# A change to a kernel

A Trainium2 kernel in raw Bass. Each change is traced through the code before it is run; then its result is given, and at the end why.

## The inputs

From the reference program:

~~~python
D_MODEL = 1024
BATCH = 1
SEQ = 256
DEPTH = 1
GRID_W = 64
CTX_LEN = 256
MLA_HEADS = 8
MLA_Q_RANK = 256
MLA_KV_RANK = 256
MLA_NOPE = 64
MLA_ROPE = 32
MLA_V = 64
MLA_SCALE = (MLA_NOPE + MLA_ROPE) ** -0.5
Q_BLOCK = 128
RET_HEADS = 4
RET_DK = 128
RET_DV = 128
RET_CHUNK = 128
D_FF = 2816
CONV_WIDTH = 3
ROPE_BASE = 10000.0
EPS = 1e-6
MLA_WIDTH = MLA_HEADS * MLA_V
RET_WIDTH = RET_HEADS * RET_DV
MIX_WIDTH = MLA_WIDTH + RET_WIDTH
IN_SIZES = (MLA_Q_RANK, MLA_KV_RANK, MLA_ROPE, RET_HEADS * RET_DK, RET_HEADS * RET_DK, RET_WIDTH, RET_WIDTH)
IN_SPLITS = tuple(int(v) for v in np.cumsum(IN_SIZES)[:-1])
IN_COLS = int(sum(IN_SIZES))
DEPTH_2 = 2
N_A_LAYERS = DEPTH_2 // 2
N_B_LAYERS = DEPTH_2 - N_A_LAYERS
CHUNK = 128
GMLP_WIDTH = 2 * D_MODEL
GMLP_GROUPS = 16
GMLP_GROUP_DIM = GMLP_WIDTH // GMLP_GROUPS
N_HEADS = 16
HEAD_DIM = D_MODEL // N_HEADS
FFN_HIDDEN = -(-8 * D_MODEL // (3 * 256)) * 256
_drawn_inputs = setup_inputs
def setup_inputs(seed=0):
    out = dict(first_inputs(seed))
    for name, value in second_inputs(seed + 1).items():
        if name != "x":
            out[name + "_2"] = value
    return out
def setup_inputs(seed=0):
    import zlib
    import numpy as np
    out = dict(_drawn_inputs(seed))
    spreads = {}
    factors = {'g_norm1': 8.0,
     'g_q': 8.0,
     'w_uq': 2.672,
     'g_kv': 8.0,
     'g_ret': 8.0,
     'g_norm2': 8.0,
     'conv_b': 8.0,
     'g_final': 2.728,
     'ada_b_2': 2.688,
     'pre_mix_g_2': 3.007,
     'post_ffn_g_2': 2.966,
     'a_b_in_2': 64.0,
     'a_ln_g_2': 56.347,
     'a_ln_b_2': 64.0,
     'kv_ada_b_2': 8.0,
     'kv_norm_g_2': 4.241,
     'k_norm_g_2': 8.0,
     'b_q_norm_g_2': 7.738,
     'post_mix_g_2': 5.688,
     'a_b_s_2': 7.993}
    for name, (base, spread) in spreads.items():
        noise = np.random.default_rng([zlib.crc32(name.encode()), seed]).standard_normal(out[name].shape)
        drawn = base * np.exp(spread * noise) if base else spread * noise
        out[name] = __import__('jax').numpy.asarray(drawn.astype(out[name].dtype))
    for name, factor in factors.items():
        out[name] = (out[name] * factor).astype(out[name].dtype)
    return out
~~~

## The kernel

This version passes the check below. Parts that the changes do not touch are left out, as marked.

~~~python
from contextlib import ExitStack
import numpy as np
import concourse.bass as bass
from concourse import mybir
ALU = mybir.AluOpType
ACT = mybir.ActivationFunctionType
AX = mybir.AxisListType
F32 = mybir.dt.float32
F32R = mybir.dt.float32r
P = 128
TOK = 256
NT = TOK // P
D = 1024
KD = D // P
EPS = 1e-6
# ... lines 16 to 21 left out
NFF = FF // P
# ... lines 23 to 28 left out
UNIT = 2048
RAW = 4
HALF = 512
CONST_PARTS = [("ident", 128), ("ones", 128), ("tri", 128), ("neg", 128), ("cos_r", 128),
               ("sin_r", 128), ("cos_m", 32), ("sin_m", 32), ("diff", 512)]
CONST_AT = {}
# ... lines 35 to 52 left out
    half = ROPE // 2
# ... lines 54 to 67 left out
COL = {}
# ... lines 69 to 75 left out
CKV = 544
# ... lines 77 to 87 left out
W_HOME = 2
def split_no(u):
    return u if u < W_HOME else u - 1 if u < W_UQ else u - 1 - len(DIRECT)
N_X, N_CTX, N_RET, N_FF0, N_MIX1, N_FF1, N_KV, N_MIX2, N_FOX, N_FF2 = range(10)
GROUPS = [
# ... lines 93 to 114 left out
EX_COLS = {"shift_scale": (0, 16), "gate_shift": (8, 16), "scale_gate": (0, 8)}
# ... lines 116 to 122 left out
R_X, R_CTX, R_C, R_RET, R_FF0, R_FIN, R_MIX1, R_LN, R_PM1, R_FF1, R_PF1, R_KV, R_KH, R_QH, R_PM2, R_FF2, R_PF2 = range(17)
R_W = [2, 2, 6, 8, 4, 4, 4, 2, 4, 4, 4, 4, 32, 32, 4, 4, 4]
R_AT = [sum(R_W[:r]) for r in range(len(R_W) + 1)]
SQ_N = [2, 2, 6, 0, 3, 3, 3, 0, 3, 3, 3, 3, 0, 0, 3, 3, 3]
SQ_BASE = [sum(SQ_N[:r]) for r in range(len(SQ_N) + 1)]
WHOLE = (R_C, R_RET, R_LN, R_KH, R_QH)
RT_N = [1 if r in WHOLE and r != R_RET else 2 for r in range(17)]
MS_STEP = {R_C: 1, R_RET: 2, R_LN: 4, R_KH: 5, R_QH: 6}
RT_BASE = [sum(RT_N[:r]) for r in range(len(RT_N) + 1)]
XN_N = [2, 0, 2, 3, 3, 3, 3, 0, 2, 3]
# ... lines 133 to 140 stand in the diff
        def sb(name, shape, dt=F32):
            return ctx.enter_context(nc.sbuf_tensor(name, shape, dt))
        def sem(name):
            return ctx.enter_context(nc.semaphore(name))
        con = sb("con", [P, CONST_W])
        col = sb("col", [P, 3 * P])
        raw = sb("raw", [P, RAW, UNIT])
        wh_at = nc.sbuf_base + (-nc.sbuf_base) % 32
        wh = sb("wh", [P, 2, UNIT], F32R)
        wl_at = nc.sbuf_base + (-nc.sbuf_base) % 32
        wl = sb("wl", [P, 2, UNIT], F32R)
        au = sb("au", [P, 2, UNIT])
        acc = sb("acc", [P, UNIT])
        x = sb("x", [P, NT, D])
        gate = sb("gate", [P, 2, D])
        postg = sb("postg", [P, D])
        hraw = sb("hraw", [P, 2, HALF])
# ... lines 158 to 165 stand in the diff
        ms = sb("ms", [P, 128])
        rt = sb("rt", [P, 128])
        rs = sb("rs", [P, 128])
        lg = sb("lg", [P, 4, 8])
        bns = sb("bns", [P, 8, 6])
        bna = sb("bna", [P, 8, 2])
        nmax = sb("nmax", [P, 32])
        psumr = sb("psumr", [P, 32])
        prec = sb("prec", [P, 32])
        credit = sb("credit", [P, 16])
        f_rows = sb("f_rows", [FH, TOK])
        bf = sb("bf", [P, FH])
# ... lines 178 to 181 left out
        ident_r = sb("ident_r", [P, P], F32R)
        neg_r = sb("neg_r", [P, P], F32R)
        KB = 1024
        sb("gap", [P, (864 - nc.sbuf_base) % KB // 4])
        h_at = nc.sbuf_base + (-nc.sbuf_base) % 32
        h_area = sb("h_area", [P, 16 * KB // 4])
        r_at = nc.sbuf_base + (-nc.sbuf_base) % 32
        r_area = sb("r_area", [P, 64 * KB // 4])
        def in_h(name, kb, shape, dt=F32):
            return nc.alloc_sbuf_tensor_at(name, shape, dt, offset=h_at + int(kb * KB))
        def in_r(name, kb, shape, dt=F32):
            return nc.alloc_sbuf_tensor_at(name, shape, dt, offset=r_at + int(kb * KB))
# ... lines 194 to 200 stand in the diff
                  + [in_r(f"mod1_b{k}", 32 + 4 * k, [P, 2 * HALF])[:, :] for k in range(4)]]
        w2_hi = in_r("w2_hi", 32, [P, 2 * CKV], F32R)
        w2_lo = in_r("w2_lo", 36.25, [P, 2 * CKV], F32R)
        ch = in_r("ch", 0, [P, KD, TOK], F32R)
        cl = in_r("cl", 8, [P, KD, TOK], F32R)
        cx = in_r("cx", 16, [P, NT, D])
        xn_c = in_r("xn_c", 24, [P, NT, D])
# ... lines 208 to 257 left out
        ps = ctx.enter_context(nc.psum_tensor("ps", [P, 8, HALF], F32))
        def const(name):
            at = CONST_AT[name]
            return con[:, at:at + dict(CONST_PARTS)[name]]
        ident, ones = const("ident"), const("ones")
# ... lines 263 to 268 left out
        def column(name, first=0, k=0):
            at = COL[(name, first)] + k
            return col[:, at:at + 1]
        def columns(name, k, n, first=0):
            at = COL[(name, first)] + k
            return col[:, at:at + n]
# ... lines 275 to 278 left out
        def bcast(ap, at, n):
            ap = ap.unsqueeze(at)
            shape = list(ap.shape)
            shape[at] = n
            return ap.broadcast_to(tuple(shape))
        in_c = sem("in_c")
# ... lines 285 to 294 stand in the diff
        in_x = sem("in_x")
        in_ctx = sem("in_ctx")
        in_small = sem("in_small")
        raw_loaded = [sem(f"raw_loaded{i}") for i in range(RAW)]
        au_loaded = [sem(f"au_loaded{i}") for i in range(2)]
        acc_zeroed = sem("acc_zeroed")
        acc_biased = sem("acc_biased")
        mod1_loaded = [[sem(f"mod1_loaded_{h}{k}") for k in range(KD)] for h in "ab"]
# ... lines 303 to 308 left out
        acc_step = sem("acc_step")
        ex_done = sem("ex_done")
        ex_taken = sem("ex_taken")
        cols_turned = sem("cols_turned")
        cols_ready = sem("cols_ready")
# ... lines 314 to 326 stand in the diff
        ms_ready = sem("ms_ready")
        rt_ready = sem("rt_ready")
        xn_ready = sem("xn_ready")
        x_ready = sem("x_ready")
# ... lines 331 to 422 left out
        for c0 in (CKV + 512, CKV + 1024, CKV, CKV + 1536):
# ... lines 424 to 455 left out
        for g in range(10):
            if g < 3:
                w, bias, c0 = a["w_ada"][0], a["b_ada"][0], g * 2048
            elif g < 6:
                w, bias, c0 = a["ada_w_2"][0], a["ada_b_2"][0], (g - 3) * 2048
            elif g == 6:
                w, bias, c0 = a["kv_ada_w_2"], a["kv_ada_b_2"], 0
            else:
                w, bias, c0 = a["ada_w_2"][1], a["ada_b_2"][1], (g - 7) * 2048
            ada.append((w[:, c0:c0 + 2048], bias[c0:c0 + 2048].rearrange("(r c) -> r c", r=1)))
        taken = []
        block = ctx.enter_context(nc.Block())
        @block.vector
        def _(dve):
            steps = [0]
            def link(ins):
                steps[0] += 1
                ins.then_inc(dve_step, 1)
                dve.wait_ge(dve_step, steps[0])
            def lo_part(u, s, i=None):
# ... lines 476 to 478 left out
                nc.vector.tensor_tensor(wl[:, s % 2, 0:n], raw[:, u % RAW, 0:n], wh[:, s % 2, 0:n].bitcast(F32),
                                        ALU.subtract).then_inc(lo_done, 1)
            def ada_part(v):
                g, k = v // 8, v % 8
                dve.wait_ge(au_loaded[v % 2], 16 * (v // 2 - 3))
                at = (16 if g > 2 else 0) + k
# ... lines 485 to 488 left out
                nc.vector.scalar_tensor_tensor(acc[:, :], au[:, v % 2, :], cs[:, at:at + 1], acc[:, :],
                                               ALU.mult, ALU.add).then_inc(acc_step, 1)
# ... lines 491 to 494 left out
            def extract_columns(g):
# ... lines 496 to 506 left out
                elif kind == "gate_shift":
                    nc.vector.tensor_copy(mod[:, n, 1, :], ps[:, ba, 0:8]).then_inc(ex_taken, 1)
# ... lines 509 to 528 left out
            def front_low(u):
# ... lines 530 to 535 left out
                nc.vector.tensor_tensor(wl[:, s % 2, D:], raw[:, u % RAW, D:], wh[:, s % 2, D:].bitcast(F32),
                                        ALU.subtract).then_inc(lo_done, 1)
# ... lines 538 to 543 left out
            def front_second(u):
                s = split_no(u)
                dve.wait_ge(hi_done, s + 1)
                nc.vector.tensor_tensor(wl[:, s % 2, D:], raw[:, u % RAW, D:], wh[:, s % 2, D:].bitcast(F32),
                                        ALU.subtract).then_inc(lo_done, 1)
                taken.append(("w", u))
            def take(u, front=False):
                if u >= N_UNITS:
                    return
                if front:
                    front_low(u)
                elif u not in DIRECT:
                    lo_part(u, split_no(u))
                taken.append(("w", u))
                if u in EXTRACT_AFTER:
                    extract(EXTRACT_AFTER[u])
                for v in ADA_AFTER.get(u, ()):
                    ada_part(v)
            def loop_ada_part(g, j, i):
# ... lines 563 to 565 left out
                nc.vector.scalar_tensor_tensor(acc[:, :], au[:, j, :], cs[:, bass.ds(16 + j + 2 * i, 1)], acc[:, :],
                                               ALU.mult, ALU.add).then_inc(acc_step, 1)
            def rstd(r, scale, src=None):
                c0, c1 = R_AT[r], R_AT[r + 1]
                nc.vector.tensor_scalar(ms[:, c0:c1], ss[:, c0:c1] if src is None else src, scale, EPS, ALU.mult,
                                        ALU.add).then_inc(ms_ready, 1)
# ... lines 572 to 585 left out
            def evac_low(n, lo, hi, pairs):
                for j in pairs:
                    k = 2 * j + 1
                    dve.wait_ge(turned, 4 * TURN_NO[n] + 2 * (j // 2) + 2)
                    dve.wait_ge(t_lo, 8 * n + max(k - 3, 0))
                    at = (j % 2) * TOK
                    nc.vector.tensor_scalar(hraw[:, 1, at:at + TOK], ps[:, TURN_BANKS[n][2 * (j // 2) + 1], at:at + TOK],
                                            mod[:, n, 0, k:k + 1], mod[:, n, 1, k:k + 1], ALU.mult, ALU.add)\
                        .then_inc(d_raw, 1)
                    for side in range(2):
                        kk = 2 * j + side
                        dve.wait_ge(t_hi, 8 * n + kk + 1)
                        nc.vector.tensor_tensor(lo[:, kk, :], hraw[:, side, at:at + TOK], hi[:, kk, :].bitcast(F32),
                                                ALU.subtract).then_inc(t_lo, 1)
# ... lines 600 to 602 left out
            def residual(t, parts, slot, ready, bank):
                for i, cc in enumerate(parts):
                    dve.wait_ge(*ready[i])
                    link(nc.vector.tensor_tensor(xn[:, t, cc], acc_part(t, cc, bank), gate[:, slot, cc], ALU.mult))
                    nc.vector.tensor_tensor(x[:, t, cc], x[:, t, cc], xn[:, t, cc], ALU.add).then_inc(x_ready, 1)
            def normed_residual(t, parts, slot, r, bank):
                for i, cc in enumerate(parts):
                    dve.wait_ge(sq_done, SQ_BASE[r] + 1 + t + i)
                    ins = nc.vector.tensor_tensor(xn[:, t, cc], acc_part(t, cc, bank), gate[:, slot, cc], ALU.mult)
                link(ins)
                row_rstd(r, t)
                for cc in parts:
                    nc.vector.scalar_tensor_tensor(x[:, t, cc], xn[:, t, cc], rs_of(r, t), x[:, t, cc], ALU.mult,
                                                   ALU.add).then_inc(x_ready, 1)
            def both_rows(place, last_unit, slot, r, x_base, bank=0):
                if r is None:
                    residual(0, whole, slot, ((acc_done, 2 * place + 1),), bank)
                    residual(1, halves, slot, ((acc_done, 2 * place + 2), (w_used, split_no(last_unit) + 1)), bank)
                else:
                    normed_residual(0, whole, slot, r, bank)
                    normed_residual(1, halves, slot, r, bank)
# ... lines 624 to 697 stand in the diff
            nc.vector.tensor_scalar(lg[:, 0, :], lg[:, 1, :], -1.0, None, ALU.mult)
            link(nc.vector.tensor_scalar(lg[:, 2, :], lg[:, 1, :], -float(TOK), None, ALU.mult))
            for h in range(RH):
                link(nc.vector.tensor_scalar(mask[:, h, 0:2, :], diff, lg[:, 1, 4 + h:5 + h], None, ALU.mult))
                nc.vector.scalar_tensor_tensor(mask[:, h, 0:2, :], diff, lg[:, 0, h:h + 1], mask[:, h, 0:2, :],
                                               ALU.mult, ALU.min).then_inc(arg_ready, 1)
            take(4)
# ... lines 705 to 739 left out
            for t in range(4):
# ... lines 741 to 745 left out
                nc.vector.tensor_copy(qk_st[:, t % 2, :, NOPE:QK], bcast(kpe[:, t, :], 1, MLA_H)).then_inc(k_full, 1)
# ... lines 747 to 766 left out
            for t in range(NT):
                nc.vector.tensor_tensor(o[:, t, 0:HALF].rearrange("p (h c) -> p h c", h=MLA_H),
                                        ps[:, t, :].rearrange("p (h c) -> p h c", h=MLA_H),
                                        bcast(prec[:, t:16:2], 2, MLA_V), ALU.mult).then_inc(o_ready, 1)
# ... lines 771 to 937 left out
            for b, (before, after) in enumerate((((62, 63), ()), ((64, 65), (66, 67)), ((68, 69), (70, 71)),
# ... lines 939 to 946 left out
                for q in range(2):
                    bias = bcast(bc[:, nb % 4, :].rearrange("p (g t) -> p g t", g=4)[:, 2 * q:2 * q + 2, :], 2, NT)
# ... lines 949 to 970 left out
            def head_sums(sq, r, done):
# ... lines 972 to 975 left out
                c0, c1 = R_AT[r], R_AT[r + 1]
                nc.vector.tensor_scalar(ms[:, c0:c1], ss[:, c0:c1], 1.0 / FD, EPS, ALU.mult,
                                        ALU.add).then_inc(ms_ready, 1)
# ... lines 979 to 986 left out
            for t in range(NT):
                c = R_AT[R_KH] + t * FH
                nc.vector.tensor_tensor(ka[:, t, :, 0:FD], k_st[:, t, :].rearrange("p (h c) -> p h c", h=FH),
                                        bcast(rs[:, c:c + FH], 2, FD), ALU.mult).then_inc(k_scaled, 1)
# ... lines 991 to 1002 left out
            nc.vector.tensor_scalar(e1, e1, 1.0, None, ALU.add).then_inc(f_pre, 1)
# ... lines 1004 to 1006 left out
            nc.vector.tensor_tensor(ls, mn, ln, ALU.subtract).then_inc(ls_ready, 1)
# ... lines 1008 to 1040 left out
            def fox_half(half):
# ... lines 1042 to 1044 left out
                for t in range(NT):
                    sums = prec[:, 16 * half + t:16 * half + 16:2]
# ... lines 1047 to 1086 left out
        def _(act):
            def hi_part(u, i=None):
                if u >= N_UNITS or u in DIRECT:
                    return
                s, n = split_no(u), width(u)
                more = 0 if i is None else 4 * i
                act.wait_ge(raw_loaded[u % RAW], 32 * (u // RAW + 1) + 8 * more)
                if s >= 2:
                    act.wait_ge(w_used, s - 1 + more)
                nc.scalar.activation(wh[:, s % 2, 0:n], raw[:, u % RAW, 0:n], ACT.Copy).then_inc(hi_done, 1)
            def front_high(u):
# ... lines 1098 to 1102 left out
                nc.scalar.activation(wh[:, s % 2, 0:D], raw[:, u % RAW, 0:D], ACT.Copy).then_inc(hi_first, 1)
                nc.scalar.activation(wh[:, s % 2, D:], raw[:, u % RAW, D:], ACT.Copy).then_inc(hi_done, 1)
            def squares(r, pieces, sqj=junk, first=0):
                for j, src in enumerate(pieces, first):
                    c = R_AT[r] + j
                    if SQ_BASE[r] + j >= 1:
                        act.wait_ge(sq_done, SQ_BASE[r] + j)
                    n = src.shape[1]
                    nc.scalar.activation(sqj[:, 0:n], src, ACT.Square, accum_out=ss[:, c:c + 1]).then_inc(sq_done, 1)
            def root(r, c0=None, c1=None, step=0):
                if c0 is None:
                    c0, c1 = R_AT[r], R_AT[r + 1]
                act.wait_ge(ms_ready, MS_STEP[r] + step)
                nc.scalar.activation(rt[:, c0:c1], ms[:, c0:c1], ACT.Sqrt).then_inc(rt_ready, 1)
            def row_root(r, t, split=False):
                c = R_AT[r]
                if not split:
                    act.wait_ge(sq_done, SQ_BASE[r] + t + 1)
                    nc.scalar.activation(rt[:, c + t:c + t + 1], ss[:, c + t:c + t + 1], ACT.Sqrt, scale=1.0 / D,
                                         bias=eps[:, :]).then_inc(rt_ready, 1)
                else:
                    act.wait_ge(sq_done, SQ_BASE[r] + 3)
                    act.wait_ge(beta_ready, links[0])
                    nc.scalar.activation(rt[:, c + 1:c + 2], ss[:, c + 2:c + 3], ACT.Sqrt, scale=1.0 / D,
                                         bias=rt[:, c + 2:c + 3]).then_inc(rt_ready, 1)
            def row_squares(r, t, src, ready):
                parts = (slice(0, D),) if t == 0 else (slice(0, HALF), slice(HALF, D))
                for i, cc in enumerate(parts):
                    act.wait_ge(*ready[i])
                    squares(r, [src(t, cc)], junk, t + i)
                    if t == 1 and i == 0:
                        c = R_AT[r]
                        act.wait_ge(sq_done, SQ_BASE[r] + 2)
                        nc.scalar.activation(rt[:, c + 2:c + 3], ss[:, c + 1:c + 2], ACT.Identity, scale=1.0 / D,
                                             bias=eps[:, :]).then_inc(beta_ready, 1)
# ... lines 1138 to 1154 left out
            def root_table():
                nc.scalar.activation(credit[:, used[0]:used[0] + 1], ident[:, 0:1], ACT.Sqrt)
                used[0] += 1
            def evac_high(n, hi, pairs):
                for j in pairs:
                    k = 2 * j
                    act.wait_ge(turned, 4 * TURN_NO[n] + 2 * (j // 2) + 1)
                    act.wait_ge(t_lo, 8 * n + max(k - 3, 0))
                    at = (j % 2) * TOK
                    nc.scalar.activation(hraw[:, 0, at:at + TOK], ps[:, TURN_BANKS[n][2 * (j // 2)], at:at + TOK],
                                         ACT.Identity, scale=mod[:, n, 0, k:k + 1], bias=mod[:, n, 1, k:k + 1])\
                        .then_inc(t_raw, 1)
                    act.wait_ge(t_raw, 4 * n + j + 1)
# ... lines 1168 to 1225 stand in the diff
            act.wait_ge(in_small, 16 * 4)
            nc.scalar.activation(lg[:, 1, :], lg[:, 3, :], ACT.Exp).then_inc(lg_exp, 1)
            hi_part(3)
            act.wait_ge(latents, 1)
            for t in range(4):
# ... lines 1231 to 1235 left out
            hi_part(4)
            def masks(h):
# ... lines 1238 to 1241 left out
                nc.scalar.activation(mask[:, h, 2:4, :], diff, ACT.Exp, scale=lg[:, 0, h:h + 1],
                                     bias=lg[:, 2, h:h + 1])
                nc.scalar.activation(mt[:, h % 2], diff, ACT.Exp, scale=lg[:, 1, 4 + h:5 + h],
                                     bias=lg[:, 2, 4 + h:5 + h]).then_inc(mask_exp, 1)
# ... lines 1246 to 1279 left out
            for t in range(NT):
                for part, (h0, h1) in enumerate(((0, 5), (5, 8))):
                    act.wait_ge(q_proj, 2 * t + part + 1)
                    nc.scalar.activation(qk_st[:, t, h0:h1, :],
                                         ps[:, 4 + 2 * t + part, 0:(h1 - h0) * QK].rearrange("p (h c) -> p h c",
                                                                                              h=h1 - h0),
                                         ACT.Copy).then_inc(q_evac, 1)
# ... lines 1287 to 1291 left out
            def turn_keys(t):
                for half in range(2):
                    act.wait_ge(k_turned, 2 * t + half + 1)
                    nc.scalar.activation(kt_m[:, 4 * half:4 * half + 4, t * P:(t + 1) * P],
                                         ps[0:QK, 2 * (t % 2) + half, :].rearrange("p (h c) -> p h c", h=4),
                                         ACT.Copy).then_inc(kt_ready, 1)
            for t in range(4):
                for half in range(2):
# ... lines 1300 to 1305 left out
                    nc.scalar.activation(qk_st[:, t % 2, 4 * half:4 * half + 4, 0:NOPE], src[:, :, 0:NOPE],
                                         ACT.Copy).then_inc(k_evac, 1)
# ... lines 1308 to 1310 left out
            def copy_probs(it):
# ... lines 1312 to 1314 left out
                nc.scalar.activation(prob_t[:, 1, :], ps[:, 7, :], ACT.Copy).then_inc(pt_act, 1)
            for it in range(2 * MLA_H):
# ... lines 1317 to 1319 left out
                nc.scalar.activation(prob[:, it % 2, :], ps[:, SCORE_BANKS[it % 4], :], ACT.Exp,
                                     bias=nmax[:, it:it + 1], accum_out=psumr[:, it:it + 1]).then_inc(p_ready, 1)
# ... lines 1322 to 1324 left out
            for q in range(6):
                act.wait_ge(r_turned, q + 1)
                if q < 2:
                    dst = rqt[:, 2 * q:2 * q + 2, :]
                    src = ps[:, 4 + q, :].rearrange("p (h t) -> p h t", h=2)
                    nc.scalar.activation(dst, src, ACT.Copy).then_inc(rt_evac, 1)
# ... lines 1331 to 1349 left out
            def ffn(f):
# ... lines 1351 to 1359 left out
                def first_step(pp, i=None):
                    more = 0 if i is None else 4 * i
                    c, bank = pp % 2, 4 + pp % 4
                    if f == 0:
                        up_wait(pp, i)
                        act.wait_ge(hid_pool, pp - 1 + CREDIT + more)
                        for half in range(2):
                            nc.scalar.activation(hu[:, c, half, :], ps[:, bank, half * TOK:(half + 1) * TOK],
                                                 ACT.Identity, scale=at_("conv_w", 0, 44 + half * NFF + pp, i),
                                                 bias=at_("conv_b", 0, half * NFF + pp, i)).then_inc(conv_base, 1)
# ... lines 1370 to 1378 left out
                def high_step(pp, i=None):
# ... lines 1380 to 1385 left out
                    nc.scalar.activation(dst, hid[:, pp % 2:pp % 2 + 1, :], ACT.Copy).then_inc(gh_done, 1)
# ... lines 1387 to 1428 left out
            for b, (before, after) in enumerate((((62, 63), ()), ((64, 65), (66, 67)), ((68, 69), (70, 71)),
# ... lines 1430 to 1437 left out
                nc.scalar.activation(yh[:, b % 2], yr[:, :, :], ACT.Copy).then_inc(yh_ready, 1)
# ... lines 1439 to 1463 left out
            nc.scalar.activation(f_rows[:, :], ps[0:FH, 4, 0:TOK], ACT.Copy).then_inc(f_copied, 1)
# ... lines 1465 to 1493 left out
            def fox_copy(h):
# ... lines 1495 to 1497 left out
                nc.scalar.activation(prob_ft[:, 1, :], ps[:, 7, 0:384], ACT.Copy).then_inc(fpt_act, 1)
            for h in range(FH):
# ... lines 1500 to 1502 left out
                for t in range(NT):
                    lo_, hi_ = (0, P) if t == 0 else (P, 3 * P)
                    nc.scalar.activation(prob_f[:, h % 2, lo_:hi_], ps[:, fox_bank(h), lo_:hi_], ACT.Exp,
                                         bias=nmax[:, 2 * h + t:2 * h + t + 1],
# ... lines 1507 to 1523 left out
        def _(pe):
# ... lines 1525 to 1534 left out
            def turn(n, src):
                for t in range(NT):
                    for b in range(4):
                        pe.wait_ge(xn_ready, XN_BASE[n] + 1 + (t if XN_N[n] == 2 or b < 2 else 2 * t))
                        for q in range(2):
                            k = 4 * (b // 2) + b % 2 + 2 * q
                            at = q * TOK + t * P
# ... lines 1542 to 1545 left out
            def column_products(g, j0, j1):
                c0, c1 = EX_COLS[GROUPS[g][0]]
# ... lines 1548 to 1553 left out
            def turn_heads_half(n, src, half):
                if half == 1:
                    pe.wait_ge(t_raw, 4 * n + 2)
                    pe.wait_ge(d_raw, 4 * n + 2)
                for t in range(NT):
                    if n == N_CTX:
                        pe.wait_ge(xnc_ready, t + 1)
                    elif half == 1 or n == N_X:
                        pe.wait_ge(xn_ready, XN_BASE[n] + 1 + t)
                    for b in (2 * half, 2 * half + 1):
                        for q in range(2):
                            k = 4 * half + b % 2 + 2 * q
                            at = q * TOK + t * P
                            ins = nc.tensor.transpose(ps[:, TURN_BANKS[n][b], at:at + P], src[:, t, k * P:(k + 1) * P],
                                                      ident)
                        if t == 1:
                            ins.then_inc(turned, 1)
# ... lines 1571 to 1629 left out
                        pe.wait_ge(ex_taken, e + 1)
                    q = q0 + h
                    nc.tensor.matmul(ps[:, bank, :], ones, acc[:, q * HALF:(q + 1) * HALF], start=True, stop=True)\
                        .then_inc(ex_done, 1)
# ... lines 1634 to 1673 stand in the diff
                if u == W_HOME:
                    pe.wait_ge(w2_lo_done, 1)
                    return (w2_hi[:, :].rearrange("p (k c) -> p k c", c=CKV),
                            w2_lo[:, :].rearrange("p (k c) -> p k c", c=CKV))
                return unit(u, CKV)
            def latent_part(u, tiles, kks=range(3)):
                w_hi, w_lo = latent_weights(u)
                for kk in kks:
                    k = 3 * u + kk
                    if k >= KD:
                        break
                    first, last = k == 0, k == KD - 1
                    pe.wait_ge(t_lo, 8 * (N_X if tiles is lat else N_CTX) + k + 1)
                    for hi, lo, t in tiles:
                        tt = slice(t * P, (t + 1) * P)
                        if tiles is lat:
                            three(ps[:, 6, t * 256:(t + 1) * 256], hi[:, k, tt], lo[:, k, tt], w_hi[:, kk, 0:256],
                                  w_lo[:, kk, 0:256], first and t == 0, last)
                        bank = t if tiles is lat else (7, 4)[t]
                        ins = three(ps[:, bank, 0:CKV - 256], hi[:, k, tt], lo[:, k, tt], w_hi[:, kk, 256:],
                                    w_lo[:, kk, 256:], first, last)
                if tiles is con_:
                    ins.then_inc(w_used if u < W_HOME else latents, 1)
            for k in range(KD):
                mod1_product(0, k)
                if k == 4:
                    pe.wait_ge(in_rows, 16 * (sum(len(r) for r in VEC_TILES) - FIRST_ROWS))
# ... lines 1701 to 1721 stand in the diff
            pe.wait_ge(d_raw, 4 * N_X + 4)
            latent_part(0, con_)
            latent_part(1, con_)
            latent_part(W_HOME, con_)
            for u, tiles, banks, freed in ((3, lat + con_, (0, 2, 3, 5), 3), (5, lat + con_, (1, 4, 6, 7), 10),
                                           (7, lat, (0, 2), 12), (9, lat, (3, 5), 14)):
# ... lines 1728 to 1759 left out
            for t in range(NT):
# ... lines 1761 to 1763 left out
                for h in range(MLA_H):
                    at = (h % 2) * TOK + t * P
# ... lines 1766 to 2060 left out
            def fox_scores(h):
                bank = fox_bank(h)
                held = [j for j in range(h) if fox_bank(j) == bank]
# ... lines 2064 to 2072 left out
                nc.tensor.matmul(ps[:, bank, 0:P], qt_f[:, h, 0:P], kt_f[:, h, 0:P], start=True, stop=False,
                                 skip_group_check=True)
                nc.tensor.matmul(ps[:, bank, P:3 * P], qt_f[:, h, P:2 * P], kt_f[:, h, :], start=False, stop=False,
                                 skip_group_check=True)
                own = ps[:, bank, :].rearrange("p (a c) -> p a c", a=2)[:, :, 0:P]
                nc.tensor.matmul(own, ident_r[:, :], bcast(neg_r[:, :], 1, 2), start=False, stop=True,
                                 skip_group_check=True).then_inc(fs_done, 1)
# ... lines 2080 to 2121 left out
        def _(pool):
            steps = [0]
            def link(ins):
                steps[0] += 1
                ins.then_inc(pool_step, 1)
                pool.wait_ge(pool_step, steps[0])
# ... lines 2128 to 2162 left out
            nc.gpsimd.tensor_copy(ident_r[:, :], ident).then_inc(neg_ready, 1)
# ... lines 2164 to 2237 left out
        def _(sp):
            def send(u):
# ... lines 2240 to 2242 left out
                if u >= RAW:
                    q = u - RAW
                    if q == W_UQ:
                        sp.wait_ge(q_proj, 4)
                    elif q == W_UKV:
                        sp.wait_ge(kv_proj, 8)
                    elif q == W_HOME:
                        sp.wait_ge(w2_lo_done, 1)
                    else:
                        sp.wait_ge(lo_done, split_no(q) + 1)
# ... lines 2253 to 2256 left out
                else:
                    chunks = src.shape[1]
                    dst = dst.rearrange("p (k c) -> p k c", k=chunks)
                    for part in (slice(0, chunks // 2), slice(chunks // 2, chunks)):
                        sp.dma_start(dst[:, part], src[:, part])\
                            .then_inc(raw_loaded[u % RAW], 16)
            def send_up(f, slot, b, h):
                dst = raw[:, slot, :].rearrange("p (k s c) -> p k s c", k=4, s=2)
                src = pair_blocks(up_w[f], b, h)
                for s in range(2):
                    sp.dma_start(dst[:, :, s], src[:, :, s]).then_inc(raw_loaded[slot], 16)
            def send_ada(v):
# ... lines 2269 to 2275 stand in the diff
                sp.dma_start(au[:, v % 2, :], ada[v // 8][0][k * P:(k + 1) * P, :]).then_inc(au_loaded[v % 2], 16)
            def send_rows(t, first, last):
                r = sum(n for _, _, n in VEC_TILES[t][:first])
                for name, at, n in VEC_TILES[t][first:last]:
                    v = a[name]
# ... lines 2281 to 2284 left out
                    sp.dma_start(vrow[r:r + n, t, :], v[at:at + n * P].rearrange("(r c) -> r c", c=P))\
                        .then_inc(in_c if name in ("c", "c_ctx", "c_2") else in_rows, 16)
                    r += n
            def send_chunk(half, k):
                w = ada[0][0].rearrange("(k p) (s h n) -> k p s h n", p=P, s=2, h=2)
                sp.dma_start(mod1_w[half][k].rearrange("p (s n) -> p s n", s=2), w[k, :, :, half, :])\
                    .then_inc(mod1_loaded[half][k], 16)
            send_rows(0, 0, FIRST_ROWS)
            sp.dma_start(con[:, 0:P], a["shape_consts"][:, 0:P]).then_inc(in_ident, 16)
            for k in range(5):
                send_chunk(0, k)
# ... lines 2296 to 2310 stand in the diff
            sp.dma_start(con[:, P:], a["shape_consts"][:, P:]).then_inc(in_const, 16)
            send_ada(8)
            send_ada(9)
            k = 0
            loops = {UP[f] + 2: f for f in range(3)}
            while k < len(taken):
                kind, n = taken[k]
                if kind == "w" and n in loops:
                    f = loops[n]
                    assert taken[k:k + 16] == [("w", n + j) for j in range(16)]
                    u0 = n + RAW
                    with sp.Fori(0, 4) as i:
                        for j in range(4):
                            sp.wait_ge(lo_done, split_no(n + j) + 1 + 4 * i)
                            send_up(f, (u0 + j) % RAW, 3 + j // 2 + 2 * i, j % 2)
                            if f in LOOP_GROUP and j < 2:
                                v = 8 * LOOP_GROUP[f] + j
                                sp.wait_ge(acc_step, v - 9 + 2 * i)
# ... lines 2329 to 2340 left out
            for i, (t, cc) in enumerate(((0, slice(0, D)), (1, slice(0, HALF)), (1, slice(HALF, D)))):
                sp.wait_ge(x_ready, X_PF2 + i + 1)
                sp.dma_start(out[0, t * P:(t + 1) * P, cc], x[:, t, cc]).then_inc(out_sent, 16)
            sp.wait_ge(out_sent, 48)
# ... lines 2345 to 2365 left out
~~~

## The check

Each version is built for the chip and then run in the instruction-level simulator with its race detector on. The run must end, and the outputs must be finite and agree with the reference within bounds. A version can fail by a data race, a semaphore race, a deadlock, NaN or inf, wrong values, a read of memory that it has not written, or a refusal by the build. The simulator fills memory that was never written with NaN and refuses most reads of bytes that still belong to an earlier tile.

## Change 1, to the kernel above

~~~diff
--- before.py
+++ after.py
@@ -133,8 +133,6 @@
 XN_BASE = [sum(XN_N[:n]) for n in range(len(XN_N) + 1)]
 X_FF0, X_FIN, X_END, X_PM1, X_PF1, X_PM2, X_PF2 = (3 * i for i in range(7))
 FIRST_ROWS = 3
-SPLIT = ((1, 2, 3, 4, 5, 6), (2, 4, 6))
-SPLIT_PLACE = ((0, 1, 2, 3, 0, 1), (2, 3, 2))
 def build(nc, a, out):
     ctx = ExitStack()
     with ctx:
@@ -158,8 +156,6 @@
         eps = sb("eps", [P, 1])
         junk = hraw[:, :, :].rearrange("p a c -> p (a c)")
         cs = sb("cs", [P, 24])
-        cs4 = sb("cs4", [P, KD, 4], F32R)
-        cs0 = sb("cs0", [P, 4])
         modf = sb("modf", [P, 2, 16, 2])
         mod = sb("mod", [P, 10, 2, KD])
         ss = sb("ss", [P, 128])
@@ -194,7 +190,6 @@
         hh = in_h("hh", 0, [P, KD, TOK], F32R)
         hl = in_h("hl", 8, [P, KD, TOK], F32R)
         xn = in_r("xn", 52, [P, NT, D])
-        m1 = [in_r("m1_a", 48, [4, 2 * HALF]), in_r("m1_b", 60, [4, 2 * HALF])]
         mod1_w = [[place(f"mod1_a{k}", kb, [P, 2 * HALF])[:, :] for k, (place, kb) in
                    enumerate([(in_h, 4 * j) for j in range(4)] + [(in_r, 4 * j) for j in range(4)])],
                   [au[:, k // 2, (k % 2) * D:(k % 2 + 1) * D] for k in range(4)]
@@ -285,10 +280,6 @@
         in_ident = sem("in_ident")
         in_const = sem("in_const")
         c_cols = sem("c_cols")
-        cs_low = sem("cs_low")
-        m_hi = sem("m_hi")
-        m_lo = sem("m_lo")
-        cs0_zero = sem("cs0_zero")
         xnc_ready = sem("xnc_ready")
         d_raw = sem("d_raw")
         in_rows = sem("in_rows")
@@ -314,13 +305,9 @@
         cs_ready = sem("cs_ready")
         mod1_used = sem("mod1_used")
         mod1_ready = sem("mod1_ready")
-        m1_act = sem("m1_act")
-        m1_dve = sem("m1_dve")
         w2_hi_done = sem("w2_hi_done")
         w2_lo_done = sem("w2_lo_done")
         latents = sem("latents")
-        m1_sum = sem("m1_sum")
-        m1_turned = sem("m1_turned")
         lg_exp = sem("lg_exp")
         lg_ready = sem("lg_ready")
         sq_done = sem("sq_done")
@@ -624,74 +611,48 @@
                 dve.wait_ge(x_ready, x_base + 3)
             nc.vector.memset(nmax[:, :], 0.0).then_inc(hid_dve, CREDIT)
             nc.vector.memset(eps[:, :], EPS)
-            nc.vector.memset(cs0[:, :], 0.0).then_inc(cs0_zero, 1)
             nc.vector.memset(mod[:, N_RET, 0, 0:4], 1.0)
             nc.vector.memset(mod[:, N_RET, 1, :], 0.0)
             nc.vector.memset(mod[:, N_FOX, 0, :], 1.0)
             link(nc.vector.memset(mod[:, N_FOX, 1, :], 0.0))
-            dve.wait_ge(cs_ready, 3)
-            nc.vector.tensor_tensor(cs4[:, :, 2:4], cs[:, 0:16].rearrange("p (j k) -> p k j", j=2),
-                                    cs4[:, :, 0:2].bitcast(F32), ALU.subtract).then_inc(cs_low, 1)
-            def split_place(half, i):
-                at = SPLIT_PLACE[half][i]
-                return at // 2, slice((at % 2) * D, (at % 2 + 1) * D)
-            def mod1_low(half, i):
-                slot, cc = split_place(half, i)
-                dve.wait_ge(m_hi, half * len(SPLIT[0]) + i + 1)
-                nc.vector.tensor_tensor(wl[:, slot, cc], mod1_w[half][SPLIT[half][i]],
-                                        wh[:, slot, cc].bitcast(F32), ALU.subtract).then_inc(m_lo, 1)
             def mod1_columns(half):
-                dve.wait_ge(m1_turned, half + 1)
-                m1t = ps[:, 2 * half, 0:32].rearrange("p (s k j) -> p s k j", s=2, j=4)
+                dve.wait_ge(mod1_used, KD * half + KD)
+                sums = ps[:, 2 * half, 0:16].rearrange("p (s k j) -> p s k j", s=2, j=2)
                 bias = columns("b_ada", 0, 16).rearrange("p (s k) -> p s k", s=2)[:, :, 4 * half:4 * half + 4]
-                parts = [modf[:, j, 0:8, :].rearrange("p (s k) j -> p s k j", s=2) for j in range(2)]
-                link(nc.vector.tensor_tensor(parts[0], m1t[:, :, :, 2:4], bcast(bias, 3, 2), ALU.add))
-                link(nc.vector.tensor_tensor(parts[1], m1t[:, :, :, 0:2], parts[0], ALU.add))
+                link(nc.vector.tensor_tensor(modf[:, half, 0:8, :].rearrange("p (s k) j -> p s k j", s=2), sums,
+                                             bcast(bias, 3, 2), ALU.add))
                 for j, n in ((0, N_X), (1, N_CTX)):
-                    nc.vector.tensor_copy(mod[:, n, 1, 4 * half:4 * half + 4], modf[:, 1, 0:4, j])
-                    ins = nc.vector.scalar_tensor_tensor(mod[:, n, 0, 4 * half:4 * half + 4], modf[:, 1, 4:8, j], 1.0,
+                    nc.vector.tensor_copy(mod[:, n, 1, 4 * half:4 * half + 4], modf[:, half, 0:4, j])
+                    ins = nc.vector.scalar_tensor_tensor(mod[:, n, 0, 4 * half:4 * half + 4], modf[:, half, 4:8, j], 1.0,
                                                          columns("g_norm1", 4 * half, 4), ALU.add, ALU.mult)
                 ins.then_inc(mod1_ready, 1)
                 dve.wait_ge(mod1_ready, half + 1)
-            def mod1_copy(half):
-                dve.wait_ge(m1_sum, 2 * half + 2)
-                nc.vector.tensor_copy(m1[half][0:4, HALF:], ps[0:4, 2 * half + 1, :]).then_inc(m1_dve, 1)
-            for i in range(4):
-                mod1_low(0, i)
             dve.wait_ge(cols_turned, 3)
             for t, rows in enumerate(VEC_ROWS):
                 ins = nc.vector.tensor_copy(col[:, t * P:t * P + rows], ps[:, 7, t * P:t * P + rows])
             ins.then_inc(cols_ready, 1)
-            mod1_low(0, 4)
-            mod1_low(0, 5)
             dve.wait_ge(cols_ready, 1)
             nc.vector.tensor_copy(mod[:, N_RET, 0, 4:8], columns("g_ret", 0, 4))
-            mod1_copy(0)
-            mod1_columns(0)
             for t in range(NT):
                 normalise(R_X, t, whole)
-            mod1_low(1, 0)
+            mod1_columns(0)
+            evac_low(N_X, hl, hh, (0,))
             take(0)
-            evac_low(N_X, hl, hh, (0,))
-            mod1_low(1, 1)
             evac_low(N_X, hl, hh, (1,))
-            mod1_low(1, 2)
-            mod1_copy(1)
+            take(1)
             mod1_columns(1)
-            take(1)
-            evac_low(N_X, hl, hh, (2,))
+            evac_low(N_X, hl, hh, (2, 3))
+            dve.wait_ge(w2_hi_done, 1)
+            nc.vector.tensor_tensor(w2_lo[:, :], raw[:, W_HOME, 0:2 * CKV], w2_hi[:, :].bitcast(F32), ALU.subtract)\
+                .then_inc(w2_lo_done, 1)
+            taken.append(("w", W_HOME))
             for t in range(NT):
                 row_rstd(R_CTX, t)
                 nc.vector.tensor_scalar(xn_c[:, t, :], cx[:, t, :], rs_of(R_CTX, t), None, ALU.mult)\
                     .then_inc(xnc_ready, 1)
-            evac_low(N_X, hl, hh, (3,))
-            dve.wait_ge(w2_hi_done, 1)
-            nc.vector.tensor_tensor(w2_lo[:, :], raw[:, W_HOME, 0:2 * CKV], w2_hi[:, :].bitcast(F32), ALU.subtract)\
-                .then_inc(w2_lo_done, 1)
-            taken.append(("w", W_HOME))
+            evac_low(N_CTX, cl, ch, range(4))
             for v in ADA_AFTER[W_HOME]:
                 ada_part(v)
-            evac_low(N_CTX, cl, ch, range(4))
             take(3)
             dve.wait_ge(in_const, 16)
             dve.wait_ge(lg_exp, 1)
@@ -1168,58 +1129,28 @@
                     nc.scalar.activation(hi[:, k, :], hraw[:, 0, at:at + TOK], ACT.Copy).then_inc(t_hi, 1)
                     act.wait_ge(d_raw, 4 * n + j + 1)
                     nc.scalar.activation(hi[:, k + 1, :], hraw[:, 1, at:at + TOK], ACT.Copy).then_inc(t_hi, 1)
-            def mod1_high(half, i):
-                k, at = SPLIT[half][i], SPLIT_PLACE[half][i]
-                act.wait_ge(mod1_loaded[half][k], 16)
-                held = [(h, j) for h in range(half + 1) for j in range(len(SPLIT[h]) if h < half else i)
-                        if SPLIT_PLACE[h][j] == at]
-                if held:
-                    h, j = held[-1]
-                    act.wait_ge(mod1_used, (KD - 1) * h + SPLIT[h][j] + 1)
-                nc.scalar.activation(wh[:, at // 2, (at % 2) * D:(at % 2 + 1) * D], mod1_w[half][k], ACT.Copy)\
-                    .then_inc(m_hi, 1)
-            def mod1_copy(half):
-                act.wait_ge(m1_sum, 2 * half + 1)
-                nc.scalar.activation(m1[half][0:4, 0:HALF], ps[0:4, 2 * half, :], ACT.Copy).then_inc(m1_act, 1)
             act.wait_ge(in_ident, 16)
             nc.scalar.activation(credit[:, 15:16], ident[:, 0:1], ACT.Silu)
             act.wait_ge(c_cols, 1)
             nc.scalar.activation(cs[:, :], ps[:, 6, 0:24], ACT.Silu).then_inc(cs_ready, 1)
-            act.wait_ge(cs_ready, 1)
-            nc.scalar.activation(cs4[:, :, 0:2], cs[:, 0:16].rearrange("p (j k) -> p k j", j=2), ACT.Copy)\
-                .then_inc(cs_ready, 1)
-            act.wait_ge(cs0_zero, 1)
-            nc.scalar.activation(cs0[:, 0:2], cs[:, 0:16:8], ACT.Copy).then_inc(cs_ready, 1)
             root_table()
-            for i in range(6):
-                mod1_high(0, i)
             act.wait_ge(in_x, 16)
-            squares(R_X, [x[:, 0, :]], xn[:, 0, :])
-            mod1_copy(0)
-            squares(R_X, [x[:, 1, :]], xn[:, 0, :], 1)
             for t in range(NT):
+                squares(R_X, [x[:, t, :]], xn[:, 0, :], t)
                 row_root(R_X, t)
-            mod1_high(1, 0)
-            act.wait_ge(mod1_used, SPLIT[0][-1] + 1)
-            hi_part(0)
             act.wait_ge(mod1_ready, 1)
             evac_high(N_X, hh, (0,))
-            mod1_high(1, 1)
+            hi_part(0)
             evac_high(N_X, hh, (1,))
-            mod1_high(1, 2)
-            mod1_copy(1)
-            act.wait_ge(mod1_used, KD - 1 + SPLIT[1][-1] + 1)
             hi_part(1)
-            act.wait_ge(in_ctx, 16)
-            squares(R_CTX, [cx[:, 0, :]], xn_c[:, 0, :])
             act.wait_ge(mod1_ready, 2)
-            evac_high(N_X, hh, (2,))
-            squares(R_CTX, [cx[:, 1, :]], xn_c[:, 0, :], 1)
-            for t in range(NT):
-                row_root(R_CTX, t)
-            evac_high(N_X, hh, (3,))
+            evac_high(N_X, hh, (2, 3))
             act.wait_ge(raw_loaded[W_HOME], 32)
             nc.scalar.activation(w2_hi[:, :], raw[:, W_HOME, 0:2 * CKV], ACT.Copy).then_inc(w2_hi_done, 1)
+            act.wait_ge(in_ctx, 16)
+            for t in range(NT):
+                squares(R_CTX, [cx[:, t, :]], xn_c[:, 0, :], t)
+                row_root(R_CTX, t)
             evac_high(N_CTX, ch, range(4))
             def take_evac(out_, src, fn=ACT.Copy):
                 nc.scalar.activation(out_, src, fn).then_inc(evac, 1)
@@ -1634,40 +1565,14 @@
             pe.wait_ge(in_ident, 16)
             pe.wait_ge(in_c, 16 * FIRST_ROWS)
             nc.tensor.transpose(ps[:, 6, 0:24], vrow[0:24, 0, :], ident[0:24, 0:24]).then_inc(c_cols, 1)
-            pe.wait_ge(cs_ready, 3)
+            pe.wait_ge(cs_ready, 1)
             def mod1_product(half, k):
-                if k in SPLIT[half]:
-                    i = SPLIT[half].index(k)
-                    slot, c0 = SPLIT_PLACE[half][i] // 2, (SPLIT_PLACE[half][i] % 2) * D
-                    pe.wait_ge(cs_low, 1)
-                    pe.wait_ge(m_lo, half * len(SPLIT[0]) + i + 1)
-                    for q in range(2):
-                        qc = slice(c0 + q * HALF, c0 + (q + 1) * HALF)
-                        nc.tensor.matmul(ps[0:4, 2 * half + q, :], cs4[:, k, :], wh[:, slot, qc], start=False,
-                                         stop=False, skip_group_check=True)
-                        ins = nc.tensor.matmul(ps[0:2, 2 * half + q, :], cs4[:, k, 0:2], wl[:, slot, qc], start=False,
-                                               stop=False, skip_group_check=True)
-                else:
-                    pe.wait_ge(mod1_loaded[half][k], 16)
-                    for q in range(2):
-                        w = mod1_w[half][k][:, q * HALF:(q + 1) * HALF]
-                        if k == 0:
-                            ins = nc.tensor.matmul(ps[0:4, 2 * half + q, :], cs0[:, :], w, start=True, stop=False,
-                                                   skip_group_check=True)
-                        else:
-                            ins = nc.tensor.matmul(ps[0:2, 2 * half + q, :], cs[:, k:k + 9:8], w, start=False,
-                                                   stop=k == KD - 1, skip_group_check=True)
-                        if k == KD - 1:
-                            ins.then_inc(m1_sum, 1)
-                if k < KD - 1:
-                    ins.then_inc(mod1_used, 1)
-            def mod1_turn(half):
-                pe.wait_ge(m1_act, half + 1)
-                pe.wait_ge(m1_dve, half + 1)
+                pe.wait_ge(mod1_loaded[half][k], 16)
                 for c in range(8):
-                    ins = nc.tensor.transpose(ps[:, 2 * half, 4 * c:4 * c + 4], m1[half][0:4, c * P:(c + 1) * P],
-                                              ident[0:4, 0:4])
-                ins.then_inc(m1_turned, 1)
+                    ins = nc.tensor.matmul(ps[:, 2 * half, 2 * c:2 * c + 2], mod1_w[half][k][:, c * P:(c + 1) * P],
+                                           cs[:, k:k + 9:8], start=k == 0 and c == 0, stop=k == KD - 1,
+                                           skip_group_check=True)
+                ins.then_inc(mod1_used, 1)
             lat = [(hh, hl, t) for t in range(NT)]
             con_ = [(ch, cl, t) for t in range(NT)]
             def latent_weights(u):
@@ -1701,21 +1606,25 @@
                     for t, n in enumerate(VEC_ROWS):
                         nc.tensor.transpose(ps[:, 7, t * P:t * P + n], vrow[0:n, t, :], ident[0:n, 0:n])\
                             .then_inc(cols_turned, 1)
-            mod1_turn(0)
+            turn_heads_half(N_X, xn, 0)
             mod1_product(1, 0)
             mod1_product(1, 1)
-            turn_heads_half(N_X, xn, 0)
-            for k in range(2, KD):
-                mod1_product(1, k)
-            turn_heads_half(N_X, xn, 1)
             pe.wait_ge(mod1_ready, 1)
             latent_part(0, lat, (0,))
-            mod1_turn(1)
-            latent_part(0, lat, (1, 2))
-            latent_part(1, lat)
+            mod1_product(1, 2)
+            mod1_product(1, 3)
+            latent_part(0, lat, (1,))
+            mod1_product(1, 4)
+            turn_heads_half(N_X, xn, 1)
+            latent_part(0, lat, (2,))
+            mod1_product(1, 5)
+            latent_part(1, lat, (0,))
+            mod1_product(1, 6)
+            mod1_product(1, 7)
+            latent_part(1, lat, (1, 2))
+            latent_part(W_HOME, lat)
             pe.wait_ge(mod1_ready, 2)
             turn_heads_half(N_CTX, xn_c, 0)
-            latent_part(W_HOME, lat)
             turn_heads_half(N_CTX, xn_c, 1)
             pe.wait_ge(cols_ready, 1)
             pe.wait_ge(t_raw, 4 * N_X + 4)
@@ -2269,7 +2178,7 @@
                 if v >= 80 or v // 8 in LOOP_GROUP.values():
                     return
                 if v < 10:
-                    sp.wait_ge(mod1_used, KD - 1 + 2 * (v - 8) + 2)
+                    sp.wait_ge(mod1_used, KD + 2 * (v - 8) + 2)
                 else:
                     sp.wait_ge(acc_step, v - 9)
                 k = v % 8
@@ -2296,15 +2205,15 @@
             send_rows(0, FIRST_ROWS, len(VEC_TILES[0]))
             for t in (1, 2):
                 send_rows(t, 0, len(VEC_TILES[t]))
+            sp.dma_start(x[:, :, :], a["x"][0].rearrange("(t p) d -> p t d", p=P)).then_inc(in_x, 16)
             for k in range(5, KD):
                 send_chunk(0, k)
-            sp.dma_start(x[:, :, :], a["x"][0].rearrange("(t p) d -> p t d", p=P)).then_inc(in_x, 16)
-            send_chunk(1, 0)
-            send_chunk(1, 1)
             send(0)
-            for k in range(2, KD):
+            for k in range(6):
                 send_chunk(1, k)
             send(1)
+            send_chunk(1, 6)
+            send_chunk(1, 7)
             sp.dma_start(cx[:, :, :], a["ctx"][0].rearrange("(t p) d -> p t d", p=P)).then_inc(in_ctx, 16)
             send(2)
             send(3)
~~~

### Trace

1. The diff, in order.
   - `SPLIT` and `SPLIT_PLACE` go.
   - SBUF tensors `cs4`, `cs0` and the alias `m1` go.
   - Semaphores `cs_low`, `m_hi`, `m_lo`, `cs0_zero`, `m1_act`, `m1_dve`, `m1_sum` and `m1_turned` go.
   - Vector: the `cs0` memset with its increment and the split helpers go. `mod1_columns` reads `ps[:, 2 * half, 0:16]`, and the normalise, evacuation and take calls move.
   - Scalar: `mod1_high`, `mod1_copy`, the `cs4`/`cs0` copies and `act.wait_ge(cs0_zero, 1)` go. `squares` and `row_root` are fused into one loop per source, and evacuations move.
   - Tensor: `mod1_product` becomes eight matmuls into banks 0 and 2. Turns and latent parts are interleaved differently.
   - SP: `send_ada` waits on a new count, and the `x`, chunk and unit order changes.

2. Removed names. `cs4`, `cs0`, `m1` and the eight semaphores have no remaining use in the printed lines. SBUF use shrinks.

3. New matmul. Stationary `mod1_w[half][k][:, c*P:(c+1)*P]` is [128, 128] F32, moving `cs[:, k:k+9:8]` takes columns k and k+8, and the output is [128, 2] in one bank. For k=0, c=0, start clears the bank's bits. For c=1..7 at k=0 the columns have clear bits and are overwritten; for k=1..7 they accumulate. The Trainium skill's PSUM page describes this idiom as sound for disjoint columns of one bank. Columns 2c..2c+1 for c=0..7 fill 0:16, which `(s k j)` with s=2, k=4, j=2 reads exactly. This closes.

4. Counts of `mod1_used`. Half 0 gives 8 increments and half 1 gives 8 more. `mod1_columns` waits for 8 and then 16. `send_ada(8)` waits for 8+0+2=10, when b0 and b1 (`au[:, 0]`) are consumed; `send_ada(9)` waits for 12, when b2 and b3 are consumed. These agree.

5. Aliased areas. `hh` and `hl` cover the h area, where a0..a3 lived. `evac_high` waits `mod1_ready` 1 and `evac_low` follows `mod1_columns(0)`, so both come after `mod1_used` 8. `w2_hi` at r 32 overlaps b4 and b5, but is written after `mod1_ready` 2. `ch` and `cl` at r 0..16 overlap a4..a7 and come later still. `cx` at 16..24 and `xn_c` at 24..32 overlap no chunk. This closes.

6. Could the new interleaving deadlock? PE turns half 0 after `xn_ready`. Vector and scalar evacuate pair 0 after `mod1_ready` 1, and `take(0)` needs `hi_part(0)`, which follows `evac_high(N_X, hh, (0,))`. `latent_part(0, lat, (0,))` needs `t_lo` 1 and unit 0, both available. Half 1 of the turn waits `t_raw` and `d_raw` 2, from pair 1, which follows `take(0)`. `latent_part(1, lat, (0,))` needs unit 1, sent after chunk 5 and taken before `mod1_columns(1)`. Products 6 and 7 then raise `mod1_used` to 16, pairs 2 and 3 follow, and k=4..7 become available. No cycle shows.

7. Banks. Half-1 sums accumulate in bank 2 across `turn_heads_half(N_X, xn, 1)`. `TURN_BANKS` is left out. The version before the change ran that turn while half-1 sums lay in banks 2 and 3 with no wait for their copy, so banks 2 and 3 cannot be among its targets in a version that passes. Latents use banks 0, 1 and 6, and bank 0 is first overwritten after `mod1_ready` 1. Nothing found here.

8. Which waits went with the removed scalar blocks? Vector issues `memset(eps[:, :], EPS)` with no increment. Its next increment used to be `nc.vector.memset(cs0[:, :], 0.0).then_inc(cs0_zero, 1)`, and scalar waited `act.wait_ge(cs0_zero, 1)` before `row_root`. That was what put the `eps` memset ahead of the scalar read.

   After the change, scalar's route to `row_root(R_X, 0)` is `in_ident`, `c_cols`, `in_x`, then `sq_done`. `in_ident` and `in_x` come from DMAs, `c_cols` from a PE transpose printed after waits on DMA semaphores, and `sq_done` from scalar itself. The activation reads `bias=eps[:, :]`.

   Does anything else order it? `hid_dve` sits on the `nmax` memset, which is before `eps`. The `link` on the `N_FOX` memset raises `dve_step` and is waited by vector alone. `cols_ready` and `xn_ready` come from vector, but scalar waits on neither here. `row_root` is printed whole and contains no vector wait for the unsplit case. So the write of `eps` by vector and the read by scalar have no ordering. In time the memset is very likely much earlier than the arrival of `x`, so the value would probably be right; the accesses still lack an order.

9. The junk target of the squares. Scalar now runs `squares(R_X, [x[:, t, :]], xn[:, 0, :], t)` then `row_root(R_X, t)` for t=0 and 1.
   - t=0: the square writes `xn[:, 0, :]`, `sq_done` reaches 1, and the root raises `rt_ready`.
   - t=1: the square waits `sq_done` 1 and writes `xn[:, 0, :]` again, over all 1024 columns.

   Vector's `normalise(R_X, 0, whole)` writes the normalised row tile to `xn[:, 0, :]`. Its body is left out; `RT_N` gives two roots for R_X, so it can start from the first root. Previously both squares preceded both roots on the scalar queue, so the first root came after the second junk write. Now the first root comes before it, and nothing printed separates the second junk write from vector's write or from PE's transposing read.

10. The same shape stands for the context, with the vector write printed: `row_rstd(R_CTX, t)` then `tensor_scalar(xn_c[:, t, :], ...)`, against `squares(R_CTX, [cx[:, t, :]], xn_c[:, 0, :], t)` at t=1. The second square overwrites `xn_c[:, 0, :]` after `row_root(R_CTX, 0)` has released vector. Unless the left-out `row_rstd` waits for the second root, this is unordered too. If the junk landed last, `xn_c` would also hold squares in place of normalised rows.

11. `cs` itself: scalar writes it and raises `cs_ready` to 1; PE waits 1 before `cs[:, k:k+9:8]`. Vector formerly waited `cs_ready` 3; its `ada_part` reads `cs` only after `evac_low`, which follows PE products ordered behind `cs_ready`. This closes.

12. Weighing. The arithmetic, counts, aliases and liveness hold. The unordered `eps` access follows from the printed lines on every schedule and is among the first met. The `xn[:, 0, :]` write-write overlap comes next, in nearly the same moment, and the `xn_c` one later. All are unordered accesses to the same SBUF bytes by two engines, so the forecast is a data race report before any comparison of outputs.

Verdict before the run: it fails with a data race (chance of passing: 7 in 100).

### Result

The version failed with a data race.

~~~text
RaceCondition: Single-core race (core 0)
READ(eps) without proper synchronization with prior op WRITE(eps) which is DVE instruction #2, but this READ is only synchronized with DVE instructions through #0.
Prior Instruction I-123 : DVE Memset out=[dt.float32@eps_set:[[1, 128], [1, 1]]] mode=Const constant=897988541 
Current Instruction I-1975 : ACT Activation wait:S[sq_done]>=1 out=[dt.float32@rt_set:[[128, 128], [1, 1]]] in=[dt.float32@ss_set:[[128, 128], [1, 1]], dt.float32@eps_set:[[1, 128], [1, 1]], 0.0009765625, 0] func=ActivationFunctionType.Sqrt  update:S[rt_ready]++1
~~~

## Trying a fix

Step 8 found it: I-123 is vector's `eps` memset, DVE #2; I-1975 is `row_root(R_X, 0)`, waiting only for `sq_done` 1 from scalar. A semaphore replacing `cs0_zero` must order them. Steps 9 and 10 name two junk overwrites; writing junk to row tile `t` mends both.

~~~diff
--- before.py
+++ after.py
@@ -281,4 +281,5 @@
         in_const = sem("in_const")
         c_cols = sem("c_cols")
+        eps_ready = sem("eps_ready")
         xnc_ready = sem("xnc_ready")
         d_raw = sem("d_raw")
@@ -611,5 +612,5 @@
                 dve.wait_ge(x_ready, x_base + 3)
             nc.vector.memset(nmax[:, :], 0.0).then_inc(hid_dve, CREDIT)
-            nc.vector.memset(eps[:, :], EPS)
+            nc.vector.memset(eps[:, :], EPS).then_inc(eps_ready, 1)
             nc.vector.memset(mod[:, N_RET, 0, 0:4], 1.0)
             nc.vector.memset(mod[:, N_RET, 1, :], 0.0)
@@ -1135,7 +1136,8 @@
             nc.scalar.activation(cs[:, :], ps[:, 6, 0:24], ACT.Silu).then_inc(cs_ready, 1)
             root_table()
+            act.wait_ge(eps_ready, 1)
             act.wait_ge(in_x, 16)
             for t in range(NT):
-                squares(R_X, [x[:, t, :]], xn[:, 0, :], t)
+                squares(R_X, [x[:, t, :]], xn[:, t, :], t)
                 row_root(R_X, t)
             act.wait_ge(mod1_ready, 1)
@@ -1150,5 +1152,5 @@
             act.wait_ge(in_ctx, 16)
             for t in range(NT):
-                squares(R_CTX, [cx[:, t, :]], xn_c[:, 0, :], t)
+                squares(R_CTX, [cx[:, t, :]], xn_c[:, t, :], t)
                 row_root(R_CTX, t)
             evac_high(N_CTX, ch, range(4))
~~~

The memset waits for nothing, so scalar's new wait cannot deadlock, and it covers every later read of `eps`. Square 1 now writes only row tile 1, which vector normalises after the second root; both tiles lie clear of the chunks. No count changes and no SBUF is added. The remaining risk is the left-out `TURN_BANKS`: the second half turn now runs while latents are open in banks 0, 1 and 6. That is likely safe. Chance of passing: 81 in 100.

The patched version passed the check.

The run passed with no race on `eps` left: the new increment and wait give the write and its reader a real order. The patch cures the fault and keeps change 1's interleaving. The "must" is too strong: scalar could instead wait for `dve_step` 1, which vector's `link` on the `N_FOX` memset raises after the `eps` memset. The two junk hunks were not tested alone, and their need rested on the left-out `normalise` and `row_rstd`; the patched version was not run on a chip.

## Why change 1 failed

The rule is in the Trainium skill's overview: engines run in parallel and synchronize only through semaphores. Before change 1, `act.wait_ge(cs0_zero, 1)` protected the read, since the `cs0` memset followed the `eps` memset on vector. So did a path through the tensor engine, which waited for `m_lo` from vector before it raised the `m1_sum` that scalar awaited.

On a chip the order is missing too, but the memset is issued early and the read follows the load of `x`, so a stale bias is unlikely; not run.

The trace in hindsight. Step 8 decided it. Its "That was what put the `eps` memset ahead of the scalar read" is too narrow, since the path through `m_lo` and `m1_sum` ordered the two as well. Step 2's "SBUF use shrinks" does not follow: `gap` pads the base up to 864 bytes modulo 1 KB before `h_at`, so it can take up the bytes that `cs4` and `cs0` free. Step 7 rested on the left-out `TURN_BANKS`. Steps 9 and 10 rested on the left-out bodies of `normalise` and `row_rstd`, so step 12's "All are unordered accesses" is firmer than step 10 allowed. The failing run stopped at `eps`, and the patched version writes each square to its own row tile, so neither run settles those overlaps. The pass shows that the simulator found no fault in the counts, banks and interleaving of steps 3 to 7.

To carry over. When a change removes a semaphore or a wait, check which earlier accesses of the signalling engine it also ordered for the waiting engine. Each conflicting pair between two engines that remains needs some path of increments and waits between its two accesses; one wait may serve several pairs.
